# A change to a kernel

A Trainium2 kernel in raw Bass. Each change is traced through the code before it is run; then its result is given, and at the end why.

## The inputs

From the reference program:

~~~python
D_MODEL = 1024
BATCH = 1
SEQ = 512
DEPTH = 1
HEAD_DIM = 64
NSA_HEADS = 8
NSA_KV_GROUPS = 2
NSA_HPG = NSA_HEADS // NSA_KV_GROUPS
CMP_BLOCK = 32
CMP_STRIDE = 16
CMP_HIDDEN = 256
SEL_BLOCK = 64
SEL_TOPK = 16
NSA_WINDOW = 512
Q_BLOCK = 128
FORCE_SCORE = 1e6
DIL_GROUPS = ((128, 1), (512, 4), (2048, 16))
DIL_HPG = 4
DIL_HEADS = DIL_HPG * len(DIL_GROUPS)
DIL_BLOCK = 128
D_FF = -(-8 * D_MODEL // (3 * 256)) * 256
NSA_Q = NSA_HEADS * HEAD_DIM
NSA_KV = 3 * 2 * NSA_KV_GROUPS * HEAD_DIM
NSA_GATE = NSA_HEADS * 3
DIL_QKV = 3 * DIL_HEADS * HEAD_DIM
MERGE_GATE = 2 * D_MODEL
IN_SPLITS = tuple(int(c) for c in np.cumsum([NSA_Q, NSA_KV, NSA_GATE, DIL_QKV]))
D_IN = NSA_Q + NSA_KV + NSA_GATE + DIL_QKV + MERGE_GATE
NSA_OUT = NSA_HEADS * HEAD_DIM
DIL_OUT = DIL_HPG * HEAD_DIM
N_ALIBI = NSA_HEADS + DIL_HEADS
EPS = 1e-6
NEG_INF = -1e30
TINY = 1e-30
kernel_name = "hybrid_nsa_dilated_alibi_trunk"
_drawn_inputs = setup_inputs
def setup_inputs(seed: int = 0) -> dict:
    key = jax.random.key(seed)
    ks = jax.random.split(key, 16)
    def nrm(k, shape, fan):
        return jax.random.normal(k, shape, jnp.float32) * (fan ** -0.5)
    def gain(k, shape):
        return 1.0 + 0.01 * jax.random.normal(k, shape, jnp.float32)
    return {
        "x": jax.random.normal(ks[0], (BATCH, SEQ, D_MODEL), jnp.float32),
        "norm_mix": gain(ks[1], (DEPTH, D_MODEL)),
        "w_in": nrm(ks[2], (DEPTH, D_MODEL, D_IN), D_MODEL),
        "pe_k": 0.1 * jax.random.normal(ks[3], (DEPTH, CMP_BLOCK, HEAD_DIM), jnp.float32),
        "pe_v": 0.1 * jax.random.normal(ks[4], (DEPTH, CMP_BLOCK, HEAD_DIM), jnp.float32),
        "w_ck1": nrm(ks[5], (DEPTH, CMP_BLOCK * HEAD_DIM, CMP_HIDDEN), CMP_BLOCK * HEAD_DIM),
        "w_ck2": nrm(ks[6], (DEPTH, CMP_HIDDEN, HEAD_DIM), CMP_HIDDEN),
        "w_cv1": nrm(ks[7], (DEPTH, CMP_BLOCK * HEAD_DIM, CMP_HIDDEN), CMP_BLOCK * HEAD_DIM),
        "w_cv2": nrm(ks[8], (DEPTH, CMP_HIDDEN, HEAD_DIM), CMP_HIDDEN),
        "w_up_nsa": nrm(ks[9], (DEPTH, NSA_OUT, D_MODEL), NSA_OUT),
        "w_up_dil": nrm(ks[10], (DEPTH, DIL_OUT, D_MODEL), DIL_OUT),
        "w_out": nrm(ks[11], (DEPTH, D_MODEL, D_MODEL), D_MODEL),
        "norm_ffn": gain(ks[12], (DEPTH, D_MODEL)),
        "w_ffn_in": nrm(ks[13], (DEPTH, D_MODEL, 2 * D_FF), D_MODEL),
        "w_ffn_out": nrm(ks[14], (DEPTH, D_FF, D_MODEL), D_FF),
        "norm_final": gain(ks[15], (D_MODEL,)),
    }
def setup_inputs(seed=0):
    import zlib
    import numpy as np
    out = dict(_drawn_inputs(seed))
    spreads = {}
    factors = {'norm_mix': 8.0, 'pe_k': 8.0, 'pe_v': 10.514, 'norm_ffn': 33.077, 'norm_final': 32.717}
    for name, (base, spread) in spreads.items():
        noise = np.random.default_rng([zlib.crc32(name.encode()), seed]).standard_normal(out[name].shape)
        drawn = base * np.exp(spread * noise) if base else spread * noise
        out[name] = __import__('jax').numpy.asarray(drawn.astype(out[name].dtype))
    for name, factor in factors.items():
        out[name] = (out[name] * factor).astype(out[name].dtype)
    return out
~~~

## The kernel

This version passes the check below. Parts that the changes do not touch are left out, as marked.

~~~python
from contextlib import ExitStack
import concourse.bass as bass
from concourse import mybir
F32 = mybir.dt.float32
F32R = mybir.dt.float32r
I32 = mybir.dt.int32
ALU = mybir.AluOpType
ACT = mybir.ActivationFunctionType
AX = mybir.AxisListType
P = 128
D = 1024
S = 512
KC = D // P
TT = S // P
HD = 64
NH = 8
NG = 3
DIL = (1, 4, 16)
FF = 2816
FT = FF // P
CMP = 32
PP = 16
CH = 256
EPS = 1e-6
NEG = -1e30
TINY = 1e-30
QSCALE = HD ** -0.5
SLOPE = [2.0 ** (-8.0 * k / 20) for k in range(1, 21)]
SLOPE_DIL = [SLOPE[0:4], SLOPE[4:8], SLOPE[16:20]]
SLOPE_NSA = SLOPE[8:16]
C_Q, C_KC, C_KS, C_VS, C_KW, C_VW = 0, 512, 768, 896, 1024, 1152
C_QB, C_GM = 1304, 3608
VA_N = 280
U_CMP, U_QB, U_KB, U_VB, U_QA, U_KA, U_VA, U_GM, U_UP, U_WO, U_IN, U_OUT = 0, 1, 4, 7, 10, 12, 13, 14, 22, 26, 30, 52
N_UNITS = U_OUT + FT // 2
SLOT = KC * VA_N
TILES = [(u, a) for u in range(U_UP) for a in range(4 if u in (7, 8, 9, 13) else 2)]
FIRST_TILE = {u: TILES.index((u, 0)) for u in range(U_UP)}
LAST_TILE = {u: max(n for n, t in enumerate(TILES) if t[0] == u) for u in range(U_UP)}
Q_OFF = [0, 128, 384, 768]
S_PLACE = [(1, 384), (2, 0), (1, 0), (0, 0)]
K_OFF = [0, 512, 1024, 896]
K_PLACE = [(3, 0), (4, 0), (5, 0), (4, 384)]
B_OFF = [0, 128, 384, 640]
B_PLACE = [(1, 256), (0, 0), (0, 256), (1, 0)]
def schedule():
    jobs = [("tile", n) for n in range(FIRST_TILE[U_QB + 2] + 1)]
    jobs += [("cmp_hidden", 0), ("tile", FIRST_TILE[U_QB + 2] + 1), ("cmp_kv", 0)]
    jobs += [("tile", n) for n in range(FIRST_TILE[U_KB], FIRST_TILE[U_QA])]
    tile = iter(range(FIRST_TILE[U_QA], len(TILES)))
    for m in range(6):
        jobs += [("dil_scores", m), ("tile", next(tile))]
    jobs += [("tile", next(tile)), ("tile", next(tile)), ("dil_merge", 0), ("tile", next(tile)), ("tile", next(tile))]
    for m in range(6):
        jobs.append(("dil_turn", m))
        if m:
            jobs.append(("dil_out", m - 1))
        jobs.append(("dil_scores", 6 + m))
    jobs += [("dil_out", 5), ("dil_merge", 1), ("cmp_scores", 0), ("tile", next(tile)), ("dil_turn", 6),
             ("cmp_scale", 0), ("tile", next(tile)), ("dil_turn", 7), ("dil_out", 6), ("cmp_turn", 0)]
    for m in range(8, 12):
        jobs += [("dil_turn", m), ("dil_out", m - 1)]
    jobs += [("dil_out", 11)]
    for n in range(4 * 4):
        jobs.append(("scores", n))
        if n:
            jobs.append(("turn", n - 1))
        if n not in (4, 8, 12, 15):
            jobs.append(("tile", next(tile)))
        if n:
            jobs.append(("out", n - 1))
    jobs += [("turn", 15), ("tile", next(tile)), ("out", 15), ("tile", next(tile))]
    return jobs
SCHEDULE = schedule()
NSA_FROM = SCHEDULE.index(("scores", 0))
TILE_BANK = {}
for _at, (_job, _n) in enumerate(SCHEDULE):
    if _job == "tile":
        TILE_BANK[_n] = 4 + _n if _n < 2 else 7 if _at > NSA_FROM else 6 + _n % 2
def by_act(n):
    return U_VB <= TILES[n][0] < U_QA or TILES[n][0] == U_VA
def evac_count(n):
    return sum(by_act(v) == by_act(n) for v in range(LAST_TILE[U_CMP] + 1, n + 1))
# ... lines 84 to 93 left out
def raw_count(u):
    return 16 * sum(unit_parts(v)[0] for v in range(u % 2, u + 1, 2))
def trunk(nc, x, norm_mix, w_in, pe_k, pe_v, w_ck1, w_ck2, w_cv1, w_cv2, w_up_nsa, w_up_dil,
          w_out, norm_ffn, w_ffn_in, w_ffn_out, norm_final, out, scratch):
    with ExitStack() as ctx:
        def sem(name):
            return ctx.enter_context(nc.semaphore(name))
        def at(name, shape, offset, dt=F32):
            return nc.alloc_sbuf_tensor_at(name, [P, *shape], dt, offset=offset)
        A = BASE
        E = A + 32768
        Fo = E + 26624
        B = Fo + 10240
        C = B + 6 * 4 * SLOT
        Dd = C + 16384
        G = Dd + 36864
        H = G + 4 * 4400
# ... lines 111 to 114 left out
        qa = at("qa", [4, S], C)
        ka = at("ka", [2, S], C + 8192)
        va = at("va", [TT, 256], C + 12288)
# ... lines 118 to 125 left out
        dp = at("dil_p", [2, 1920], E)
        dbias = at("dil_bias", [4, 512], E + 15360)
        nbias = at("nsa_bias", [2, S], H + 14464)
        sp = at("probs", [2, 1280], E + 16384)
        cbias = at("cmp_bias", [TT, NH, CMP], H + 4096)
        yhi, ylo = (at(f"y_{k}", [6, S], E + o, F32R) for k, o in (("hi", 0), ("lo", 12288)))
        pt = at("probs_t", [2, 1280], Fo)
        ident = at("ident", [P], G)
        dist = at("dist", [S], G + 512, I32)
# ... lines 135 to 139 left out
        pc_t = at("pc_t", [2, S], G + 7168)
        hs = at("hs", [4, 2 * CMP], G + 11264)
        kc = at("kc", [2 * CMP], G + 12288)
        vc = at("vc", [2, HD], G + 12544)
        w2k = at("w2k", [2, 2, HD], G + 13056)
        w2v = at("w2v", [2, HD], G + 14080)
        crows = at("crows", [P], G + 14592)
# ... lines 147 to 164 left out
        ya = at("ya", [4, S], H)
# ... lines 166 to 180 left out
        ps = [ctx.enter_context(nc.psum_tensor(f"bank{i}", [P, 512], F32)) for i in range(8)]
# ... lines 182 to 192 left out
        tile_ready, tile_evac_act, tile_evac_dve = (sem(k) for k in ("tile_ready", "tile_evac_act", "tile_evac_dve"))
        gm_tanh = sem("gm_tanh")
        cmp_tile_ready, blk_ready, h_ready, h_tanh, hs_ready = (
            sem(k) for k in ("cmp_tile_ready", "blk_ready", "h_ready", "h_tanh", "hs_ready"))
        kv_ready, kv_evac = sem("kv_ready"), sem("kv_evac")
# ... lines 198 to 200 left out
        dp_ready, dt_ready, dt_evac_act, dt_evac_dve, do_ready, do_evac = (
            sem(k) for k in ("dp_ready", "dt_ready", "dt_evac_act", "dt_evac_dve", "do_ready", "do_evac"))
        cs_ready, cs_added, cs_sub, cs_exp, cp_ready, ct_ready, ct_evac = (
            sem(k) for k in ("cs_ready", "cs_added", "cs_sub", "cs_exp", "cp_ready", "ct_ready", "ct_evac"))
        gate_tanh, gate_ready = sem("gate_tanh"), sem("gate_ready")
        s_ready, s_max, s_exp, p_ready, t_ready, t_evac_act, t_evac_dve, o_ready, y_evac = (
            sem(k) for k in ("s_ready", "s_max", "s_exp", "p_ready", "t_ready", "t_evac_act", "t_evac_dve",
                             "o_ready", "y_evac"))
        y_hi, y_lo = sem("y_hi"), sem("y_lo")
        ab_ready, m_sum, m_hi, m_lo = (sem(k) for k in ("ab_ready", "m_sum", "m_hi", "m_lo"))
        wo_ready, x2_sum, x2_ss, h_turned, h_hi, h_lo = (
# ... lines 212 to 216 left out
        def slot_view(ring, u, k, n):
            return ring[u % 2][:, 0:k * n].rearrange("p (k n) -> p k n", k=k)
# ... lines 219 to 225 left out
            if u < U_IN - 1:
                return w_used, u - U_WO + 1
            return wo_ready, 2 * TT
        block = ctx.enter_context(nc.Block())
        @block.sync
        def _(sp_):
            w_in_v = w_in[0].rearrange("(k p) n -> p k n", p=P)
# ... lines 233 to 342 left out
        def _(pool):
            steps = [0]
            def link(ins):
                steps[0] += 1
                ins.then_inc(pool_step, 1)
                pool.wait_ge(pool_step, steps[0])
            link(pool.memset(ident[:], 0.0))
            pool.affine_select(out=ident[:], in_=ident[:], compare_op=ALU.not_equal, fill=1.0, base=0,
                               pattern=[[-1, P]], channel_multiplier=1).then_inc(consts_ready, 1)
            pool.iota(dist[:], [[-1, S]], base=384, channel_multiplier=1).then_inc(consts_ready, 1)
            link(pool.memset(cmask[:], 0.0))
            link(pool.affine_select(out=cmask[:], in_=cmask[:], compare_op=ALU.is_ge, fill=NEG, base=384,
                                    pattern=[[-1, S]], channel_multiplier=1))
            pool.affine_select(out=mask0[:], in_=cmask[:, 256:512], compare_op=ALU.is_ge, fill=NEG, base=0,
                               pattern=[[1, 256]], channel_multiplier=-1).then_inc(consts_ready, 1)
            pool.iota(distc[:], [[P, TT], [-16, CMP]], base=-31, channel_multiplier=1).then_inc(consts_ready, 1)
            link(pool.memset(maskc[:], 0.0))
            pool.affine_select(out=maskc[:], in_=maskc[:], compare_op=ALU.is_ge, fill=NEG, base=-31,
                               pattern=[[P, TT], [-16, CMP]], channel_multiplier=1).then_inc(consts_ready, 1)
        @block.scalar
        def _(act):
# ... lines 364 to 381 left out
            def turned_hi(k):
                act.wait_ge(n_turned, k + 1)
                act.activation(nhi[:, k, :], ps[k % 4][:], ACT.Copy, scale=cvec[:, k:k + 1]).then_inc(n_hi, 1)
# ... lines 385 to 394 left out
            def tile(n):
                u, a = TILES[n]
                if a == 0:
                    split_hi(u + 1)
                if u == U_CMP:
                    return
                b = ps[TILE_BANK[n]]
                if u >= U_GM:
                    act.wait_ge(tile_evac_dve, evac_count(n))
                    f = 2 * (u - U_GM) + a
                    act.activation(gm[:, f, :], gm[:, f, :], ACT.Tanh, scale=0.5).then_inc(gm_tanh, 1)
                elif by_act(n):
                    act.wait_ge(tile_ready, n - 1)
                    if u == U_VB:
                        act.wait_ge(r_in, 32)
                    if u == U_VA:
                        act.activation(gate[:, a, :], b[:, 256:VA_N], ACT.Tanh, scale=rhalf[:, 0, a:a + 1]).then_inc(gate_tanh, 1)
                    dst = va[:, a, :] if u == U_VA else vb[:, u - U_VB, a, :]
                    r_ = st[:, 3, a:a + 1] if u in (U_VB, U_VA) else rcol[:, a:a + 1]
                    act.activation(dst, b[:, 0:256], ACT.Copy, scale=r_).then_inc(tile_evac_act, 1)
            def compress():
                act.wait_ge(h_ready, 1)
                act.activation(th[:], ps[2][:, 0:256], ACT.Tanh, scale=0.5).then_inc(h_tanh, 1)
# ... lines 418 to 421 left out
            def nsa_exps(n):
                act.wait_ge(s_max, n + 1)
                exps(sp[:, n % 2, :], [(Q_OFF[i], Q_OFF[i] + P * (i + 1)) for i in range(TT)],
                     [ust[:, n % 2, 0, i:i + 1] for i in range(TT)],
                     [ust[:, n % 2, 1, i:i + 1] for i in range(TT)], s_exp)
            def y_split_hi(part):
                if part == 0:
                    act.wait_ge(do_evac, 12)
                    act.wait_ge(s_max, 16)
                    act.wait_ge(t_ready, 48)
                    act.copy(yhi[:, 4:6, :], yb[:]).then_inc(y_hi, 1)
                    act.wait_ge(y_evac, 3)
                    act.copy(yhi[:, 0:3, :], ya[:, 0:3, :]).then_inc(y_hi, 1)
                else:
                    act.wait_ge(y_evac, 4)
                    act.copy(yhi[:, 3, :], ya[:, 3, :]).then_inc(y_hi, 1)
            for job, n in SCHEDULE:
                if job == "tile":
# ... lines 440 to 451 left out
                elif job == "dil_turn":
                    act.wait_ge(dt_ready, 2 * n + 1)
                    if n >= 2:
                        act.wait_ge(do_ready, n - 1)
                    act.copy(pt[:, n % 2, 0:512], ps[2][:]).then_inc(dt_evac_act, 1)
                elif job == "cmp_scores":
                    act.wait_ge(cs_sub, 1)
                    act.activation(sc[:], sc[:], ACT.Exp).then_inc(cs_exp, 1)
                elif job == "cmp_turn":
                    for g in range(2):
                        act.wait_ge(ct_ready, g + 1)
                        act.copy(pc_t[:, g, :], ps[g][:]).then_inc(ct_evac, 1)
                elif job == "scores" and n == 0:
                    nsa_exps(0)
                elif job == "turn":
                    if n >= 2:
                        act.wait_ge(o_ready, n - 1)
                    act.wait_ge(t_ready, 3 * n + 1)
                    act.copy(pt[:, n % 2, 0:512], ps[3][:])
                    act.wait_ge(t_ready, 3 * n + 3)
                    act.copy(pt[:, n % 2, 1024:1280], ps[5][:, 0:256]).then_inc(t_evac_act, 1)
                    if n < 15:
                        nsa_exps(n + 1)
                    else:
                        y_split_hi(0)
                elif job == "out" and n % 4 == 3:
                    act.wait_ge(o_ready, n + 1)
                    act.copy(ya[:, n // 4, :], ps[6][:]).then_inc(y_evac, 1)
                    if n == 15:
                        y_split_hi(1)
            for f in range(KC):
                if f % 2 == 0:
                    split_hi(U_UP + f // 2 + 1)
                act.wait_ge(m_sum, f + 1)
                act.copy(mhi[:, f, :], mt[:, f % 2, 2, :]).then_inc(m_hi, 1)
            for u in range(U_WO + 1, U_IN + 1):
                split_hi(u)
# ... lines 489 to 532 left out
        def _(dve):
            steps = [0]
            def link(ins):
                steps[0] += 1
                ins.then_inc(dve_step, 1)
                dve.wait_ge(dve_step, steps[0])
            def split_lo(u):
                dve.wait_ge(hi_done, u + 1)
                n = unit_parts(u)[1]
                dve.tensor_tensor(wlo[u % 2][:, 0:n], raw[u % 2][:, 0:n], whi[u % 2][:, 0:n].bitcast(F32),
                                  ALU.subtract).then_inc(lo_done, 1)
# ... lines 544 to 578 left out
            def dil_bias():
                dve.wait_ge(consts_ready, 5)
                m2i = mask2[:].bitcast(I32)
                link(dve.tensor_scalar(m2i, dist[:, 384:512], 3, None, ALU.bitwise_and))
                link(dve.tensor_scalar(mask2[:], m2i, 0.0, NEG, ALU.is_gt, ALU.mult))
                link(dve.tensor_tensor(mask2[:], mask2[:], cmask[:, 384:512], ALU.add))
                for h in range(4):
                    for g, (a, b, mask) in enumerate(((0, 256, mask0[:]), (256, 384, cmask[:, 384:512]), (384, 512, mask2[:]))):
                        ins = dve.scalar_tensor_tensor(
                            out=dbias[:, h, a:b], in0=dist[:, 512 - (b - a):512],
                            scalar=-SLOPE_DIL[g][h] * min(DIL[g], 4), in1=mask, op0=ALU.mult, op1=ALU.add)
                link(ins)
            def cmp_bias():
                for h in range(NH):
                    ins = dve.scalar_tensor_tensor(out=cbias[:, :, h, :], in0=distc[:], scalar=-SLOPE_NSA[h],
                                                   in1=maskc[:], op0=ALU.mult, op1=ALU.add)
                link(ins)
            def nsa_bias(h):
                link(dve.scalar_tensor_tensor(out=nbias[:, h // 4, :], in0=dist[:], scalar=-SLOPE_NSA[h],
                                              in1=cmask[:], op0=ALU.mult, op1=ALU.add))
            def tile(n):
                u, a = TILES[n]
                if a == 0:
                    split_lo(u + 1)
                if u == U_CMP:
                    if a == 0:
                        link(dve.memset(blk[0][:], 0.0))
                        link(dve.memset(blk[1][:], 0.0))
                    dve.wait_ge(cmp_tile_ready, a + 1)
                    if a == 0:
                        dve.wait_ge(r_in, 32)
                    link(dve.tensor_tensor(ctmp[:, a, :], ps[4 + a][:], rrow[:], ALU.mult))
                    for g in range(2):
                        for s in range(2):
                            rows = slice(HD * s, HD * s + HD)
                            src = ctmp[HD * g:HD * g + HD, a, :].rearrange("p (c q s) -> p s q c", q=8, s=2)[:, s]
                            code = cvec[rows, 16 + PP * a:32 + PP * a].rearrange("p (b q) -> p b q", q=8)
                            for b in range(2):
                                ins = dve.tensor_tensor(
                                    blk[a][rows, 8 * b:8 * b + 8, g, 0:31], src[:, :, b:b + 31],
                                    code[:, b, :].unsqueeze(2).to_broadcast([HD, 8, 31]), ALU.add)
                    ins.then_inc(blk_ready, 1)
                elif u == U_VA:
                    dve.wait_ge(gate_tanh, a + 1)
                    dve.tensor_scalar(gate[:, a, :], gate[:, a, :], 0.5, 0.5, ALU.mult, ALU.add).then_inc(gate_ready, 1)
                elif not by_act(n):
                    dve.wait_ge(tile_ready, n - 1)
                    src, row = ps[TILE_BANK[n]][:], rrow[:]
                    if u < U_VB:
                        g = (u - U_QB) % 3
                        dst = (qb if u < U_KB else kb)[:, 2 * g + a, :]
                        if g:
                            dst = dst.rearrange("p (r t) -> p r t", r=4)
                            src, row = (v.rearrange("p (t r) -> p r t", r=4) for v in (src, row))
                    elif u < U_KA:
                        dst = qa[:, 2 * (u - U_QA) + a, :]
                    elif u == U_KA:
                        dst = ka[:, a, :]
                    else:
                        dst = gm[:, 2 * (u - U_GM) + a, :]
                    scale = QSCALE if u < U_KB or U_QA <= u < U_KA else 1.0
                    dve.scalar_tensor_tensor(out=dst, in0=src, scalar=scale, in1=row,
                                             op0=ALU.mult, op1=ALU.mult).then_inc(tile_evac_dve, 1)
            def compress():
                dve.wait_ge(h_tanh, 1)
                dve.scalar_tensor_tensor(out=hs[:].rearrange("p a b -> p (a b)"), in0=th[:], scalar=1.0,
                                         in1=ps[2][:, 0:256], op0=ALU.add, op1=ALU.mult).then_inc(hs_ready, 1)
            def cmp_kv():
                link(dve.memset(kc[:], 0.0))
                dve.wait_ge(kv_ready, 1)
                for g in range(2):
                    rows, cols = slice(HD * g, HD * g + HD), slice(CMP * g, CMP * g + CMP)
                    ins = dve.tensor_scalar(kc[rows, cols], ps[3][rows, cols], 0.5, None, ALU.mult)
                ins.then_inc(kv_evac, 1)
                dve.wait_ge(kv_ready, 2)
                dve.tensor_scalar(vc[:].rearrange("p g d -> p (g d)"), ps[3][:, 128:256], 0.5, None, ALU.mult).then_inc(kv_evac, 1)
                dil_bias()
                cmp_bias()
                nsa_bias(0)
                nsa_bias(4)
            def dil_scores(n):
                m = n % 6
                g, hh = m // 2, m % 2
                h = 2 * (n // 6) + hh
                dve.wait_ge(ds_ready, n + 1)
                if n >= 6:
                    dve.wait_ge(dt_ready, 2 * (n - 6) + 2)
                if n >= 2:
                    dve.wait_ge(ds_exp, n - 1)
# ... lines 668 to 753 left out
                link(dve.tensor_tensor(cst[:, 1].rearrange("p (i h) -> p i h", i=TT), c0, g0[:, :, :, 0], ALU.mult))
                dve.tensor_tensor(s3, s3, cst[:, 1].unsqueeze(2).to_broadcast([P, 32, CMP]),
                                  ALU.mult).then_inc(cp_ready, 1)
            def scores(n):
                j, b, g = n // 4, n // 2 % 2, n % 2
                h = j + 4 * g
                dve.wait_ge(s_ready, n + 1)
                if n == 0:
                    dve.wait_ge(dt_ready, 24)
                if n >= 2:
                    dve.wait_ge(t_ready, 3 * (n - 1))
                for i in range(TT):
                    bank, c = S_PLACE[i]
                    w = P * (i + 1)
                    ins = dve.tensor_tensor_reduce(
                        sp[:, n % 2, Q_OFF[i]:Q_OFF[i] + w], ps[bank][:, c:c + w], nbias[:, g, 384 - P * i:512],
                        1.0, NEG, ALU.add, ALU.max, umx[:, n % 2, i:i + 1])
                link(ins)
                dve.tensor_scalar(ust[:, n % 2, 0, :], umx[:, n % 2, :], -1.0, None, ALU.mult).then_inc(s_max, 1)
            def scale(n):
                j, b, g = n // 4, n // 2 % 2, n % 2
                h = j + 4 * g
                dve.wait_ge(s_exp, n + 1)
                link(dve.reciprocal(ust[:, n % 2, 2, :], ust[:, n % 2, 1, :]))
                link(dve.tensor_tensor(ust[:, n % 2, 3, :], ust[:, n % 2, 2, :], gate[:, :, 3 * h + 1 + b], ALU.mult))
                for i in range(TT):
                    q = sp[:, n % 2, Q_OFF[i]:Q_OFF[i] + P * (i + 1)]
                    ins = dve.tensor_scalar(q, q, ust[:, n % 2, 3, i:i + 1], None, ALU.mult)
                ins.then_inc(p_ready, 1)
            def turn(n):
                if n >= 2:
                    dve.wait_ge(o_ready, n - 1)
                dve.wait_ge(t_ready, 3 * n + 2)
                dve.tensor_copy(pt[:, n % 2, 512:1024], ps[4][:]).then_inc(t_evac_dve, 1)
            def y_split_lo(part):
                for k in ((0, 1), (2,))[part]:
                    a, b, src = ((4, 6, yb[:]), (0, 3, ya[:, 0:3, :]), (3, 4, ya[:, 3:4, :]))[k]
                    dve.wait_ge(y_hi, k + 1)
                    dve.tensor_tensor(ylo[:, a:b, :], src, yhi[:, a:b, :].bitcast(F32), ALU.subtract).then_inc(y_lo, 1)
            for job, n in SCHEDULE:
                if job == "tile":
# ... lines 795 to 818 left out
                        scale(n + 1)
                    else:
                        y_split_lo(0)
                elif job == "out" and n == 15:
                    y_split_lo(1)
                elif job == "out" and n % 4 in (1, 2) and n < 12:
                    nsa_bias(n // 4 + 1 + 4 * (n % 4 - 1))
            for f in range(KC):
                if f % 2 == 0:
                    split_lo(U_UP + f // 2 + 1)
                dve.wait_ge(ab_ready, f + 1)
                if f == 0:
                    dve.wait_ge(gm_tanh, 2 * KC)
                if f >= 2:
                    dve.wait_ge(m_hi, f - 1)
# ... lines 834 to 918 left out
        def _(pe):
            def split_product(dst, w, x_, start, stop):
                pe.matmul(dst, w[0], x_[0], start=start, stop=False)
                pe.matmul(dst, w[0], x_[1], start=False, stop=False)
                return pe.matmul(dst, w[1], x_[0], start=False, stop=stop)
# ... lines 924 to 944 left out
                return n_[:, k, :].rearrange("p (t r) -> p r t", r=4)[:, a]
            def tile_evacuated(n):
                pe.wait_ge(tile_evac_act if by_act(n) else tile_evac_dve, evac_count(n))
            def tile(n):
                u, a = TILES[n]
                if a == 0 and n:
                    pe.wait_ge(hi_done, u + 1)
                    pe.wait_ge(lo_done, u + 1)
                bank = TILE_BANK[n]
                before = [v for v in range(2, n) if TILE_BANK[v] == bank]
                if before:
                    tile_evacuated(before[-1])
                natural = U_VB <= u < U_QA or u == U_VA
                w = [slot_view(r, u, KC, VA_N if u == U_VA else 256) for r in (whi, wlo)]
                for k in range(KC):
                    if n == 0:
                        if k % 4 == 0:
                            pe.wait_ge(lo_done if k else first_lo, 1)
                        pe.wait_ge(n_lo, k + 1)
                        if k < 4:
                            turn_x(k + 4)
                    if natural:
                        g = 0 if u == U_VA else u - U_VB
                        cols = VA_N if u == U_VA else 256
                        ins = split_product(ps[bank][:, 0:cols], [token_cols(v, k, g, a) for v in (nhi, nlo)],
                                            [v[:, k, :] for v in w], k == 0, k == KC - 1)
                    else:
                        wk = [v[:, k, P * a:P * a + P] for v in w]
                        ins = split_product(ps[bank][:], wk, (nhi[:, k, :], nlo[:, k, :]), k == 0, k == KC - 1)
                ins.then_inc(cmp_tile_ready if u == U_CMP else tile_ready, 1)
            def compress():
                for kv in range(2):
                    pe.wait_ge(wck_in[kv], 16)
                    pe.wait_ge(blk_ready, kv + 1)
                    for m in range(2):
                        o = ps[2][:, 64 * (2 * kv + m):64 * (2 * kv + m) + 64]
                        for q in range(PP):
                            ins = pe.matmul(o, wck[kv][:, q, P * m:P * m + P], blk[kv][:, q].rearrange("p g c -> p (g c)"),
                                            start=(q == 0), stop=(q == PP - 1))
                ins.then_inc(h_ready, 1)
            def cmp_kv():
                pe.wait_ge(w2_in, 48)
                pe.wait_ge(hs_ready, 1)
                for m in range(2):
                    ins = pe.matmul(ps[3][:, 0:64], w2k[:, m].rearrange("p r d -> p (r d)"), hs[:, m, :],
                                    start=(m == 0), stop=(m == 1))
                ins.then_inc(kv_ready, 1)
                pe.wait_ge(kv_evac, 1)
                for g in range(2):
                    for r in range(4):
                        for m in range(2):
                            ins = pe.matmul(ps[3][32 * r:32 * r + 32, 128 + HD * g:128 + HD * g + HD],
                                            hs[:, 2 + m, CMP * g:CMP * g + CMP], w2v[:, m, :],
                                            start=(m == 0), stop=(m == 1))
                ins.then_inc(kv_ready, 1)
            def dil_scores(n):
                m = n % 6
                g, hh, t = m // 2, m % 2, n // 6
                tile_evacuated(LAST_TILE[U_KB + 2])
                if n:
                    pe.wait_ge(ds_max, n)
                rows = slice(HD * hh, HD * hh + HD)
                q, k = qb[rows, 2 * g + t, :], kb[rows, 2 * g + t, :]
                for i in range(TT):
                    lo = P * (i - 1) if g == 0 and i else P * i
                    bank, c = B_PLACE[i] if g == 0 else (0, P * i)
                    ins = pe.matmul(ps[bank][:, c:c + P * (i + 1) - lo], q[:, P * i:P * i + P], k[:, lo:P * (i + 1)],
                                    start=True, stop=True)
                ins.then_inc(ds_ready, 1)
# ... lines 1014 to 1068 left out
                                           sc[:, i, 4 * g:4 * g + 4, :].rearrange("p h n -> p (h n)"), ident[:])
                    ins.then_inc(ct_ready, 1)
            def scores(n):
                j, b, g = n // 4, n // 2 % 2, n % 2
                if n == 0:
                    pe.wait_ge(ct_evac, 2)
                else:
                    pe.wait_ge(s_max, n)
                rows = slice(HD * g, HD * g + HD)
                for i in range(TT):
                    bank, c = S_PLACE[i]
                    ins = pe.matmul(ps[bank][:, c:c + P * (i + 1)], qa[rows, j, P * i:P * i + P],
                                    ka[rows, b, 0:P * (i + 1)], start=True, stop=True)
                ins.then_inc(s_ready, 1)
            def turn(n):
                pe.wait_ge(p_ready, n + 1)
                if n:
                    pe.wait_ge(t_evac_act, n)
                    pe.wait_ge(t_evac_dve, n)
                else:
                    pe.wait_ge(do_evac, 12)
                for js in ((0,), (1, 3), (2,)):
                    for j in js:
                        bank, c = K_PLACE[j]
                        for i in range(j, TT):
                            a = Q_OFF[i] + P * j
                            ins = pe.transpose(ps[bank][:, c + P * (i - j):c + P * (i - j) + P],
                                               sp[:, n % 2, a:a + P], ident[:])
                    ins.then_inc(t_ready, 1)
            def out_(n):
                j, b, g = n // 4, n // 2 % 2, n % 2
                pe.wait_ge(t_evac_act, n + 1)
                pe.wait_ge(t_evac_dve, n + 1)
                rows = slice(HD * g, HD * g + HD)
                o = ps[6]
                if b == 0:
                    if n == 0:
                        tile_evacuated(max(v for v in TILE_BANK if TILE_BANK[v] == 6))
                    if n % 4 == 0 and n:
                        pe.wait_ge(y_evac, n // 4)
                    pe.matmul(o[rows, :], vc[CMP * j:CMP * j + CMP, g, :], pc_t[CMP * j:CMP * j + CMP, g, :],
                              start=True, stop=False)
                for k in range(TT):
                    ins = pe.matmul(o[rows, P * k:], va[:, k, 128 * b + HD * g:128 * b + HD * g + HD],
                                    pt[:, n % 2, K_OFF[k]:K_OFF[k] + P * (TT - k)],
                                    start=False, stop=(b == 1 and k == TT - 1))
                ins.then_inc(o_ready, 1)
            for job, n in SCHEDULE:
                if job == "tile":
                    tile(n)
                elif job == "cmp_hidden":
                    compress()
                elif job == "cmp_kv":
# ... lines 1122 to 1230 left out
BASE = 16512
_INS = ['x', 'norm_mix', 'w_in', 'pe_k', 'pe_v', 'w_ck1', 'w_ck2', 'w_cv1', 'w_cv2', 'w_up_nsa', 'w_up_dil',
        'w_out', 'norm_ffn', 'w_ffn_in', 'w_ffn_out', 'norm_final']
def kernel(**inputs):
# ... lines 1235 to 1240 left out
    for name in _INS:
        a = _np.ascontiguousarray(inputs[name])
        arrays[f"in_{name}_dram"] = a
        args.append(nc.dram_tensor(f"in_{name}_dram", a.shape, _mybir.dt.from_np(a.dtype), kind="ExternalInput").ap())
    args.append(nc.dram_tensor("out_0_dram", (1, S, D), F32, kind="ExternalOutput").ap())
    args.append([[nc.dram_tensor(f"scratch_{half}_{k}", (S, 4 if k < 2 else 2), F32, kind="Internal").ap()
                  for k in range(4)] for half in range(2)]
                + [[nc.dram_tensor(f"scratch_r{k}", (S,), F32, kind="Internal").ap() for k in range(2)]])
# ... lines 1249 to 1252 left out
~~~

## The check

Each version is built for the chip and then run in the instruction-level simulator with its race detector on. The run must end, and the outputs must be finite and agree with the reference within bounds. A version can fail by a data race, a semaphore race, a deadlock, NaN or inf, wrong values, a read of memory that it has not written, or a refusal by the build. The simulator fills memory that was never written with NaN and refuses most reads of bytes that still belong to an earlier tile.

## Change 1, to the kernel above

~~~diff
--- before.py
+++ after.py
@@ -41,8 +41,10 @@
 S_PLACE = [(1, 384), (2, 0), (1, 0), (0, 0)]
 K_OFF = [0, 512, 1024, 896]
 K_PLACE = [(3, 0), (4, 0), (5, 0), (4, 384)]
+T_CUTS = [(0, 512), (512, 1024), (1024, 1280)]
 B_OFF = [0, 128, 384, 640]
 B_PLACE = [(1, 256), (0, 0), (0, 256), (1, 0)]
+HALF_TILES = 22
 def schedule():
     jobs = [("tile", n) for n in range(FIRST_TILE[U_QB + 2] + 1)]
     jobs += [("cmp_hidden", 0), ("tile", FIRST_TILE[U_QB + 2] + 1), ("cmp_kv", 0)]
@@ -60,22 +62,34 @@
              ("cmp_scale", 0), ("tile", next(tile)), ("dil_turn", 7), ("dil_out", 6), ("cmp_turn", 0)]
     for m in range(8, 12):
         jobs += [("dil_turn", m), ("dil_out", m - 1)]
-    jobs += [("dil_out", 11)]
-    for n in range(4 * 4):
+    jobs += [("dil_out", 11), ("split_k", 0), ("split_q", 0), ("tile", next(tile))]
+    filled = 0
+    for n in range(2 * NH):
         jobs.append(("scores", n))
         if n:
             jobs.append(("turn", n - 1))
-        if n not in (4, 8, 12, 15):
-            jobs.append(("tile", next(tile)))
+        while filled < HALF_TILES * (n + 1) // (2 * NH):
+            filled += 1
+            if filled % 2:
+                part = next(tile)
+                jobs.append(("tile_begin", part))
+            else:
+                jobs.append(("tile", part))
         if n:
             jobs.append(("out", n - 1))
+        if n % 2 == 0 and n < 2 * NH - 2:
+            jobs.append(("split_q", n // 2 + 1))
+        if n in (0, 6, 7):
+            jobs.append(("split_k", (1, 2, 3)[(0, 6, 7).index(n)]))
+        if n in (0, 1, 7, 8):
+            jobs.append(("split_v", (0, 1, 2, 3)[(0, 1, 7, 8).index(n)]))
     jobs += [("turn", 15), ("tile", next(tile)), ("out", 15), ("tile", next(tile))]
     return jobs
 SCHEDULE = schedule()
 NSA_FROM = SCHEDULE.index(("scores", 0))
 TILE_BANK = {}
 for _at, (_job, _n) in enumerate(SCHEDULE):
-    if _job == "tile":
+    if _job in ("tile", "tile_begin") and _n not in TILE_BANK:
         TILE_BANK[_n] = 4 + _n if _n < 2 else 7 if _at > NSA_FROM else 6 + _n % 2
 def by_act(n):
     return U_VB <= TILES[n][0] < U_QA or TILES[n][0] == U_VA
@@ -126,6 +140,12 @@
         dp = at("dil_p", [2, 1920], E)
         dbias = at("dil_bias", [4, 512], E + 15360)
         nbias = at("nsa_bias", [2, S], H + 14464)
+        qst = at("q_stack", [2, S], E + 8192, F32R)
+        kst = at("k_stack", [2, 2, S], E, F32R)
+        vst = [at(f"v_stack{b}", [TT, 192], o, F32R)
+               for b, o in enumerate((Dd + 32768, G + 11264))]
+        ytmp = at("y_tmp", [S], E + 12288)
+        pthi, ptlo = (at(f"probs_t_{k}", [1280], Fo + o, F32R) for k, o in (("hi", 0), ("lo", 5120)))
         sp = at("probs", [2, 1280], E + 16384)
         cbias = at("cmp_bias", [TT, NH, CMP], H + 4096)
         yhi, ylo = (at(f"y_{k}", [6, S], E + o, F32R) for k, o in (("hi", 0), ("lo", 12288)))
@@ -140,7 +160,7 @@
         pc_t = at("pc_t", [2, S], G + 7168)
         hs = at("hs", [4, 2 * CMP], G + 11264)
         kc = at("kc", [2 * CMP], G + 12288)
-        vc = at("vc", [2, HD], G + 12544)
+        vc = at("vc", [2, 2 * HD], G + 4608)
         w2k = at("w2k", [2, 2, HD], G + 13056)
         w2v = at("w2v", [2, HD], G + 14080)
         crows = at("crows", [P], G + 14592)
@@ -203,9 +223,10 @@
         cs_ready, cs_added, cs_sub, cs_exp, cp_ready, ct_ready, ct_evac = (
             sem(k) for k in ("cs_ready", "cs_added", "cs_sub", "cs_exp", "cp_ready", "ct_ready", "ct_evac"))
         gate_tanh, gate_ready = sem("gate_tanh"), sem("gate_ready")
-        s_ready, s_max, s_exp, p_ready, t_ready, t_evac_act, t_evac_dve, o_ready, y_evac = (
-            sem(k) for k in ("s_ready", "s_max", "s_exp", "p_ready", "t_ready", "t_evac_act", "t_evac_dve",
-                             "o_ready", "y_evac"))
+        s_ready, s_max, s_exp, p_ready, t_ready, t_hi, t_lo, o_ready, y_half, y_evac = (
+            sem(k) for k in ("s_ready", "s_max", "s_exp", "p_ready", "t_ready", "t_hi", "t_lo",
+                             "o_ready", "y_half", "y_evac"))
+        q_hi, q_lo, k_hi, k_lo, v_hi, v_lo = (sem(k) for k in ("q_hi", "q_lo", "k_hi", "k_lo", "v_hi", "v_lo"))
         y_hi, y_lo = sem("y_hi"), sem("y_lo")
         ab_ready, m_sum, m_hi, m_lo = (sem(k) for k in ("ab_ready", "m_sum", "m_hi", "m_lo"))
         wo_ready, x2_sum, x2_ss, h_turned, h_hi, h_lo = (
@@ -226,6 +247,10 @@
             if u < U_IN - 1:
                 return w_used, u - U_WO + 1
             return wo_ready, 2 * TT
+        def rows_of(g):
+            return slice(HD * g, HD * g + HD)
+        def v_columns(b, g):
+            return va[:, :, 128 * b + HD * g:128 * b + HD * g + HD]
         block = ctx.enter_context(nc.Block())
         @block.sync
         def _(sp_):
@@ -430,10 +455,10 @@
                     act.wait_ge(s_max, 16)
                     act.wait_ge(t_ready, 48)
                     act.copy(yhi[:, 4:6, :], yb[:]).then_inc(y_hi, 1)
-                    act.wait_ge(y_evac, 3)
+                    act.wait_ge(y_evac, 7)
                     act.copy(yhi[:, 0:3, :], ya[:, 0:3, :]).then_inc(y_hi, 1)
                 else:
-                    act.wait_ge(y_evac, 4)
+                    act.wait_ge(y_evac, 8)
                     act.copy(yhi[:, 3, :], ya[:, 3, :]).then_inc(y_hi, 1)
             for job, n in SCHEDULE:
                 if job == "tile":
@@ -461,22 +486,46 @@
                     for g in range(2):
                         act.wait_ge(ct_ready, g + 1)
                         act.copy(pc_t[:, g, :], ps[g][:]).then_inc(ct_evac, 1)
+                elif job == "split_q":
+                    if n >= 2:
+                        act.wait_ge(s_ready, 2 * n - 2)
+                    else:
+                        act.wait_ge(dt_ready, 24)
+                    rows = rows_of(n // 4)
+                    act.copy(qst[rows, n % 2, :], qa[rows, n % 4, :]).then_inc(q_hi, 1)
+                elif job == "split_k":
+                    if n >= 2:
+                        act.wait_ge(s_ready, 5 + n)
+                    else:
+                        act.wait_ge(dt_ready, 24)
+                    for half in range(2):
+                        ins = act.copy(kst[rows_of(half), n % 2, 0, :], ka[rows_of(n // 2), n % 2, :])
+                    ins.then_inc(k_hi, 1)
+                elif job == "split_v":
+                    if n >= 2:
+                        act.wait_ge(o_ready, 5 + n)
+                    else:
+                        act.wait_ge(do_ready, 12)
+                    act.copy(vst[n % 2][:, :, HD:2 * HD], v_columns(n % 2, n // 2)).then_inc(v_hi, 1)
                 elif job == "scores" and n == 0:
                     nsa_exps(0)
                 elif job == "turn":
-                    if n >= 2:
-                        act.wait_ge(o_ready, n - 1)
-                    act.wait_ge(t_ready, 3 * n + 1)
-                    act.copy(pt[:, n % 2, 0:512], ps[3][:])
-                    act.wait_ge(t_ready, 3 * n + 3)
-                    act.copy(pt[:, n % 2, 1024:1280], ps[5][:, 0:256]).then_inc(t_evac_act, 1)
+                    if n:
+                        act.wait_ge(o_ready, n)
+                    else:
+                        act.wait_ge(do_ready, 12)
+                    for k, (a, b) in enumerate(T_CUTS):
+                        act.wait_ge(t_ready, 3 * n + k + 1)
+                        act.copy(pthi[:, a:b], ps[3 + k][:, 0:b - a]).then_inc(t_hi, 1)
                     if n < 15:
                         nsa_exps(n + 1)
                     else:
                         y_split_hi(0)
-                elif job == "out" and n % 4 == 3:
+                elif job == "out" and n % 2:
                     act.wait_ge(o_ready, n + 1)
-                    act.copy(ya[:, n // 4, :], ps[6][:]).then_inc(y_evac, 1)
+                    if n > 1:
+                        act.wait_ge(y_evac, n // 2)
+                    act.copy(ytmp[0:HD, :], ps[6][HD:P, :]).then_inc(y_half, 1)
                     if n == 15:
                         y_split_hi(1)
             for f in range(KC):
@@ -594,7 +643,7 @@
                                                    in1=maskc[:], op0=ALU.mult, op1=ALU.add)
                 link(ins)
             def nsa_bias(h):
-                link(dve.scalar_tensor_tensor(out=nbias[:, h // 4, :], in0=dist[:], scalar=-SLOPE_NSA[h],
+                link(dve.scalar_tensor_tensor(out=nbias[:, h % 2, :], in0=dist[:], scalar=-SLOPE_NSA[h],
                                               in1=cmask[:], op0=ALU.mult, op1=ALU.add))
             def tile(n):
                 u, a = TILES[n]
@@ -643,19 +692,20 @@
                 dve.wait_ge(h_tanh, 1)
                 dve.scalar_tensor_tensor(out=hs[:].rearrange("p a b -> p (a b)"), in0=th[:], scalar=1.0,
                                          in1=ps[2][:, 0:256], op0=ALU.add, op1=ALU.mult).then_inc(hs_ready, 1)
+                dil_bias()
+                cmp_bias()
+                nsa_bias(0)
+                nsa_bias(1)
             def cmp_kv():
                 link(dve.memset(kc[:], 0.0))
+                link(dve.memset(vc[:], 0.0))
                 dve.wait_ge(kv_ready, 1)
                 for g in range(2):
                     rows, cols = slice(HD * g, HD * g + HD), slice(CMP * g, CMP * g + CMP)
                     ins = dve.tensor_scalar(kc[rows, cols], ps[3][rows, cols], 0.5, None, ALU.mult)
                 ins.then_inc(kv_evac, 1)
                 dve.wait_ge(kv_ready, 2)
-                dve.tensor_scalar(vc[:].rearrange("p g d -> p (g d)"), ps[3][:, 128:256], 0.5, None, ALU.mult).then_inc(kv_evac, 1)
-                dil_bias()
-                cmp_bias()
-                nsa_bias(0)
-                nsa_bias(4)
+                dve.tensor_scalar(vc[:, :, 0:HD], ps[3][:, 128:256].rearrange("p (g d) -> p g d", g=2), 0.5, None, ALU.mult).then_inc(kv_evac, 1)
             def dil_scores(n):
                 m = n % 6
                 g, hh = m // 2, m % 2
@@ -754,9 +804,27 @@
                 link(dve.tensor_tensor(cst[:, 1].rearrange("p (i h) -> p i h", i=TT), c0, g0[:, :, :, 0], ALU.mult))
                 dve.tensor_tensor(s3, s3, cst[:, 1].unsqueeze(2).to_broadcast([P, 32, CMP]),
                                   ALU.mult).then_inc(cp_ready, 1)
+            def split_q(h):
+                rows, others = rows_of(h // 4), rows_of(1 - h // 4)
+                dve.wait_ge(q_hi, h + 1)
+                dve.tensor_tensor(qst[others, h % 2, :], qa[rows, h % 4, :], qst[rows, h % 2, :].bitcast(F32),
+                                  ALU.subtract).then_inc(q_lo, 1)
+            def split_k(m):
+                rows = rows_of(m // 2)
+                dve.wait_ge(k_hi, m + 1)
+                for half in range(2):
+                    ins = dve.tensor_tensor(kst[rows_of(half), m % 2, 1, :], ka[rows, m % 2, :],
+                                            kst[rows, m % 2, 0, :].bitcast(F32), ALU.subtract)
+                ins.then_inc(k_lo, 1)
+            def split_v(m):
+                v = vst[m % 2]
+                dve.wait_ge(v_hi, m + 1)
+                if m < 2:
+                    dve.tensor_tensor(v[:, :, 2 * HD:], ident[:, 0:HD].unsqueeze(1).to_broadcast([P, TT, HD]),
+                                      ident[:, 0:HD].unsqueeze(1).to_broadcast([P, TT, HD]), ALU.subtract)
+                dve.tensor_tensor(v[:, :, 0:HD], v_columns(m % 2, m // 2), v[:, :, HD:2 * HD].bitcast(F32),
+                                  ALU.subtract).then_inc(v_lo, 1)
             def scores(n):
-                j, b, g = n // 4, n // 2 % 2, n % 2
-                h = j + 4 * g
                 dve.wait_ge(s_ready, n + 1)
                 if n == 0:
                     dve.wait_ge(dt_ready, 24)
@@ -766,13 +834,12 @@
                     bank, c = S_PLACE[i]
                     w = P * (i + 1)
                     ins = dve.tensor_tensor_reduce(
-                        sp[:, n % 2, Q_OFF[i]:Q_OFF[i] + w], ps[bank][:, c:c + w], nbias[:, g, 384 - P * i:512],
+                        sp[:, n % 2, Q_OFF[i]:Q_OFF[i] + w], ps[bank][:, c:c + w], nbias[:, n // 2 % 2, 384 - P * i:512],
                         1.0, NEG, ALU.add, ALU.max, umx[:, n % 2, i:i + 1])
                 link(ins)
                 dve.tensor_scalar(ust[:, n % 2, 0, :], umx[:, n % 2, :], -1.0, None, ALU.mult).then_inc(s_max, 1)
             def scale(n):
-                j, b, g = n // 4, n // 2 % 2, n % 2
-                h = j + 4 * g
+                h, b = n // 2, n % 2
                 dve.wait_ge(s_exp, n + 1)
                 link(dve.reciprocal(ust[:, n % 2, 2, :], ust[:, n % 2, 1, :]))
                 link(dve.tensor_tensor(ust[:, n % 2, 3, :], ust[:, n % 2, 2, :], gate[:, :, 3 * h + 1 + b], ALU.mult))
@@ -781,10 +848,13 @@
                     ins = dve.tensor_scalar(q, q, ust[:, n % 2, 3, i:i + 1], None, ALU.mult)
                 ins.then_inc(p_ready, 1)
             def turn(n):
-                if n >= 2:
-                    dve.wait_ge(o_ready, n - 1)
-                dve.wait_ge(t_ready, 3 * n + 2)
-                dve.tensor_copy(pt[:, n % 2, 512:1024], ps[4][:]).then_inc(t_evac_dve, 1)
+                for k, (a, b) in enumerate(T_CUTS):
+                    dve.wait_ge(t_hi, 3 * n + k + 1)
+                    dve.tensor_tensor(ptlo[:, a:b], ps[3 + k][:, 0:b - a], pthi[:, a:b].bitcast(F32),
+                                      ALU.subtract).then_inc(t_lo, 1)
+            def head_out(h):
+                dve.wait_ge(y_half, h + 1)
+                dve.tensor_tensor(ya[rows_of(h // 4), h % 4, :], ps[6][0:HD, :], ytmp[0:HD, :], ALU.add).then_inc(y_evac, 1)
             def y_split_lo(part):
                 for k in ((0, 1), (2,))[part]:
                     a, b, src = ((4, 6, yb[:]), (0, 3, ya[:, 0:3, :]), (3, 4, ya[:, 3:4, :]))[k]
@@ -819,10 +889,18 @@
                         scale(n + 1)
                     else:
                         y_split_lo(0)
-                elif job == "out" and n == 15:
-                    y_split_lo(1)
-                elif job == "out" and n % 4 in (1, 2) and n < 12:
-                    nsa_bias(n // 4 + 1 + 4 * (n % 4 - 1))
+                elif job == "out" and n % 2:
+                    head_out(n // 2)
+                    if n == 15:
+                        y_split_lo(1)
+                    elif n < 12:
+                        nsa_bias(n // 2 + 2)
+                elif job == "split_q":
+                    split_q(n)
+                elif job == "split_k":
+                    split_k(n)
+                elif job == "split_v":
+                    split_v(n)
             for f in range(KC):
                 if f % 2 == 0:
                     split_lo(U_UP + f // 2 + 1)
@@ -945,7 +1023,7 @@
                 return n_[:, k, :].rearrange("p (t r) -> p r t", r=4)[:, a]
             def tile_evacuated(n):
                 pe.wait_ge(tile_evac_act if by_act(n) else tile_evac_dve, evac_count(n))
-            def tile(n):
+            def tile(n, chunks):
                 u, a = TILES[n]
                 if a == 0 and n:
                     pe.wait_ge(hi_done, u + 1)
@@ -956,7 +1034,7 @@
                     tile_evacuated(before[-1])
                 natural = U_VB <= u < U_QA or u == U_VA
                 w = [slot_view(r, u, KC, VA_N if u == U_VA else 256) for r in (whi, wlo)]
-                for k in range(KC):
+                for k in chunks:
                     if n == 0:
                         if k % 4 == 0:
                             pe.wait_ge(lo_done if k else first_lo, 1)
@@ -971,7 +1049,8 @@
                     else:
                         wk = [v[:, k, P * a:P * a + P] for v in w]
                         ins = split_product(ps[bank][:], wk, (nhi[:, k, :], nlo[:, k, :]), k == 0, k == KC - 1)
-                ins.then_inc(cmp_tile_ready if u == U_CMP else tile_ready, 1)
+                if k == KC - 1:
+                    ins.then_inc(cmp_tile_ready if u == U_CMP else tile_ready, 1)
             def compress():
                 for kv in range(2):
                     pe.wait_ge(wck_in[kv], 16)
@@ -1069,22 +1148,24 @@
                                            sc[:, i, 4 * g:4 * g + 4, :].rearrange("p h n -> p (h n)"), ident[:])
                     ins.then_inc(ct_ready, 1)
             def scores(n):
-                j, b, g = n // 4, n // 2 % 2, n % 2
+                h, b = n // 2, n % 2
                 if n == 0:
                     pe.wait_ge(ct_evac, 2)
                 else:
                     pe.wait_ge(s_max, n)
-                rows = slice(HD * g, HD * g + HD)
+                pe.wait_ge(q_lo, h + 1)
+                pe.wait_ge(k_lo, 2 * (h // 4) + b + 1)
                 for i in range(TT):
                     bank, c = S_PLACE[i]
-                    ins = pe.matmul(ps[bank][:, c:c + P * (i + 1)], qa[rows, j, P * i:P * i + P],
-                                    ka[rows, b, 0:P * (i + 1)], start=True, stop=True)
+                    w = P * (i + 1)
+                    for k in range(2):
+                        ins = pe.matmul(ps[bank][:, c:c + w], qst[:, h % 2, P * i:P * i + P], kst[:, b, k, 0:w],
+                                        start=(k == 0), stop=(k == 1))
                 ins.then_inc(s_ready, 1)
             def turn(n):
                 pe.wait_ge(p_ready, n + 1)
                 if n:
-                    pe.wait_ge(t_evac_act, n)
-                    pe.wait_ge(t_evac_dve, n)
+                    pe.wait_ge(t_lo, 3 * n)
                 else:
                     pe.wait_ge(do_evac, 12)
                 for js in ((0,), (1, 3), (2,)):
@@ -1096,26 +1177,30 @@
                                                sp[:, n % 2, a:a + P], ident[:])
                     ins.then_inc(t_ready, 1)
             def out_(n):
-                j, b, g = n // 4, n // 2 % 2, n % 2
-                pe.wait_ge(t_evac_act, n + 1)
-                pe.wait_ge(t_evac_dve, n + 1)
-                rows = slice(HD * g, HD * g + HD)
+                h, b = n // 2, n % 2
+                g, j = h // 4, h % 4
                 o = ps[6]
                 if b == 0:
                     if n == 0:
                         tile_evacuated(max(v for v in TILE_BANK if TILE_BANK[v] == 6))
-                    if n % 4 == 0 and n:
-                        pe.wait_ge(y_evac, n // 4)
-                    pe.matmul(o[rows, :], vc[CMP * j:CMP * j + CMP, g, :], pc_t[CMP * j:CMP * j + CMP, g, :],
+                    else:
+                        pe.wait_ge(y_evac, h)
+                    pe.matmul(o[:], vc[CMP * j:CMP * j + CMP, g, :], pc_t[CMP * j:CMP * j + CMP, g, :],
                               start=True, stop=False)
+                pe.wait_ge(t_lo, 3 * n + 3)
+                pe.wait_ge(v_lo, 2 * g + b + 1)
                 for k in range(TT):
-                    ins = pe.matmul(o[rows, P * k:], va[:, k, 128 * b + HD * g:128 * b + HD * g + HD],
-                                    pt[:, n % 2, K_OFF[k]:K_OFF[k] + P * (TT - k)],
-                                    start=False, stop=(b == 1 and k == TT - 1))
+                    for c, p_ in ((0, pthi), (HD, ptlo)):
+                        ins = pe.matmul(o[:, P * k:], vst[b][:, k, c:c + P], p_[:, K_OFF[k]:K_OFF[k] + P * (TT - k)],
+                                        start=False, stop=(b == 1 and k == TT - 1 and c == HD))
                 ins.then_inc(o_ready, 1)
+            begun = None
             for job, n in SCHEDULE:
-                if job == "tile":
-                    tile(n)
+                if job == "tile_begin":
+                    tile(n, range(KC // 2))
+                    begun = n
+                elif job == "tile":
+                    tile(n, range(KC // 2 if n == begun else 0, KC))
                 elif job == "cmp_hidden":
                     compress()
                 elif job == "cmp_kv":
~~~

### Trace

1. The diff in order.
 - `T_CUTS` and `HALF_TILES` are added. `schedule()` gains `split_k/q/v` and `tile_begin`; `TILE_BANK` also takes `tile_begin`.
 - New buffers: `qst` E+8192, `kst` E, `vst` Dd+32768 and G+11264, `ytmp` E+12288, `pthi`/`ptlo` Fo and Fo+5120. `vc` moves to G+4608 and doubles.
 - Semaphores: `t_evac_*` are replaced by `t_hi`, `t_lo`; new are `y_half` and `q/k/v_hi/lo`.
 - ACT: split jobs, three `pthi` copies per turn, `ytmp` on odd outs, `y_evac` waits of 7 and 8.
 - DVE: `nbias` slot h%2; `dil_bias`, `cmp_bias`, `nsa_bias` move into `compress`; split subtractions; `ptlo`; `head_out`.
 - PE: `tile(n, chunks)`; stacked `scores`; `out_` into all 128 rows of bank 6.

2. Tile count. `TILES` has 18·2 + 4·4 = 52 entries and U_QA starts at tile 26. The jobs before the loop take 26–31, 32–35, 36 and 37, and the new one takes 38. The loop's 22 halves take 11 tiles, 39–49. The tail takes 50 and 51. The iterator ends exactly. Tile 38 falls before `scores 0`, so it gets bank 6; 39 onward get bank 7.

3. Half tiles. `tile_begin` runs k 0–3 and `tile` runs 4–7, with `tile_ready` raised only at k = 7. Between the halves PE writes banks 0–6 only, so the has_written bits of bank 7 survive. Tile 40 (u=16, a=0) begins needing `hi_done` 17; unit 16 is split in ACT's job for tile 38 (u=15, a=0), earlier. No cycle.

4. `qst` and `kst`. They cover E..E+12288, inside `dp` (E..E+15360). The first writes wait `dt_ready, 24`, the last transposes out of `dp`. `split_q(h)` for h≥2 waits `s_ready, 2h-2`: scores of head h−2 are numbers 2h−4 and 2h−3, so the count is right. `split_k(2)` waits 7 (score 6 was the last b=0 reader of group 0) and `split_k(3)` waits 8. Score 8 needs `k_lo` 3, issued in loop n=6. The product is (qhi+qlo)·khi + (qhi+qlo)·klo, complete. Each start/stop pair finishes before the next group starts in bank 1.

5. `nbias`. `scores(n)` reads slot n//2%2. Out 1 comes after scores 2 in the list and writes h=2 into slot 0, last read by scores 1; scores 4 reads it next. Out 11 writes h=7 into slot 1 while scores 12 used slot 0. This closes.

6. Moved `vc`. G+4608..5632: does it land on something live? The declarations between `dist` and `pc_t` are left out. `cmask` (2048 B) and `mask0` (1024 B) would fit there, and `dil_bias`, the printed reader of `mask0`, now ends with `link(ins)` before `link(dve.memset(vc[:], 0.0))`. Nothing printed contradicts the placement. The zeroed columns 64–127 make the first `out_` matmul write zeros in rows 64–127.

7. `vst`. Columns are [lo | hi | 0]. `split_v` 0 and 1 wait `do_ready, 12`; 2 and 3 wait `o_ready` 7 and 8, after outs 6 and 7. G+11264..14336 covers `hs`, `kc`, `w2k` and part of `w2v`, all used by the compression stage long before. With c=0, `pthi` gives lo·pthi in rows 0–63 and hi·pthi in rows 64–127. With c=64, `ptlo` gives hi·ptlo in rows 0–63 and zero below. So rows 64–127 of bank 6 hold the main part of the head's output.

8. `pthi`/`ptlo`. ACT turn n waits `o_ready, n`, so out n−1 has read the old pair. PE turn n waits `t_lo, 3n`. `out_` n waits `t_lo, 3n+3`. For n=0, 1 and 15 the counts are 3, 6 and 48. DVE takes one PSUM input in `ptlo` and one in `head_out`. Legal.

9. `ytmp`. It is [S] fp32 at E+12288..14336, partitions 0–63 used. Who else owns those bytes? Among the printed buffers, `dp`, dead after `dt_ready` 24, and `ylo`: `(("hi", 0), ("lo", 12288))` with [6, S], so `ylo[:, 0, :]` is exactly E+12288..14336. When is `ylo[:, 0]` written? In `y_split_lo(0)`, which does k = 0 and 1, the second being `(0, 3, ya[:, 0:3, :])`. DVE runs it at job `turn 15`, after `y_hi` 2. `ytmp` is written for the last time at job `out 15`, after that in the list: `act.copy(ytmp[0:HD, :], ps[6][HD:P, :])`.

10. Is the order of these two writes fixed? ACT's copy waits `o_ready, 16` and `y_evac, 7`. `o_ready` 16 rests on `t_lo` 48, which DVE raises before `y_split_lo(0)`, so that alone leaves the two unordered. But between turn 15 and out 15 stands tile 50, a gate tile (u=21). ACT's `tile` waits `act.wait_ge(tile_evac_dve, evac_count(n))`, and DVE raises that count in its own tile 50, later in its queue than `y_split_lo(0)`. The Trainium skill's PSUM page calls the VectorE queue strict FIFO. ACT's dispatch line for tiles lies in a left-out part, but the printed `gm_tanh` wait of `2 * KC` needs all 16 of these calls. So `ylo[:, 0]` is written first and the `ytmp` copy follows it, ordered.

11. What remains in `ylo[:, 0]`? Does anything rewrite it? `y_split_lo(1)` writes only `ylo[:, 3:4]`. `head_out(7)` reads `ytmp` into `ya[64:128, 3]` and does not restore `ylo`. The up-projection's lines are left out, but `ylo` is the low half of y, whose `y_lo` counts gate it, and the third count comes only after `y_hi` 3, after the overwrite. So in rows 0–63 of chunk 0 the low part of head 0 has become the main part of head 7's output (hi·pthi plus nothing else). The low part should be around the rounding residue of `yhi`.

12. Size of the effect. The NSA output entering `w_up_nsa` has head 0 replaced by head 0 + head 7, finite and of ordinary magnitude. One of eight heads is off by about its own size for every token, far above a rounding bound. No NaN arises.

13. Other users of the overlap. `ylo[:, 1:3]` is E+14336..18432, clear of `ytmp`. `yhi` takes the bytes of `qst` and `kst` only after `s_max` 16. Earlier `ytmp` writes (outs 1–13) are ordered by `y_evac, n//2` against the previous `head_out`, and precede any `ylo` write. `bank 6` is rewritten only after `y_evac, h`.

14. Weighing. The buffer overlap of `ytmp` with `ylo[:, 0]` is certain on every schedule, and tile 50's wait orders the two writes, so it should show as a wrong result rather than an unordered access. A race report stays the second possibility, through unprinted lines around the moved bias work. The forecast is finite but wrong outputs.

Verdict before the run: it gives wrong values (chance of passing: 4 in 100).

### Result

The version failed with a data race.

~~~text
RaceCondition: Single-core race (core 0)
READ(y_lo_83) without proper synchronization with prior op WRITE(y_tmp_77) which is Activation instruction #283, but this READ is only synchronized with Activation instructions through #281.
Prior Instruction I-938 : ACT TensorCopy wait:S[y_evac]>=7 out=[dt.float32@y_tmp_77_set:[[512, 64], [1, 512]]] in=[dt.float32@bank6_set+32768:[[512, 64], [1, 512]]]  update:S[y_half]++1
Current Instruction I-4801 :  PE Matmult out=[dt.float32@bank0_set:[[512, 128], [1, 512]]] in=[dt.float32r@y_lo_83_set:[[3072, 128], [1, 512]], dt.float32r@w_hi0_53_set:[[2240, 128], [1, 128]]] start_tensor_calc=False stop_tensor_calc=False tile_size=(128, 128) tile_position=(0, 0) 
~~~

## Trying a fix

The message sets a PE matmul that reads `ylo` against the ACT copy into `ytmp` that waits `y_evac` 7, which is the copy of `out` 15. That read is ordered only through Activation #281, while the copy is #283. Steps 9 and 11 find the shared bytes: `ytmp` at E+12288 is exactly `ylo[:, 0, :]`. The trace's tile 50 argument orders the two writes, but step 11 wrongly holds every read back until the third `y_lo` count. PE likely reads chunk 0 after the second count, with nothing ordering the copy of `out` 15. The declaration of `ytmp` set this off. A repair must give the half sum bytes that `ylo` does not own. The head's own rows of `ya` serve: ACT writes one half there, and DVE adds the other in place.

~~~diff
--- before.py
+++ after.py
@@ -145,5 +145,4 @@
         vst = [at(f"v_stack{b}", [TT, 192], o, F32R)
                for b, o in enumerate((Dd + 32768, G + 11264))]
-        ytmp = at("y_tmp", [S], E + 12288)
         pthi, ptlo = (at(f"probs_t_{k}", [1280], Fo + o, F32R) for k, o in (("hi", 0), ("lo", 5120)))
         sp = at("probs", [2, 1280], E + 16384)
@@ -526,5 +525,5 @@
                     if n > 1:
                         act.wait_ge(y_evac, n // 2)
-                    act.copy(ytmp[0:HD, :], ps[6][HD:P, :]).then_inc(y_half, 1)
+                    act.copy(ya[rows_of(n // 8), n // 2 % 4, :], ps[6][rows_of(1 - n // 8), :]).then_inc(y_half, 1)
                     if n == 15:
                         y_split_hi(1)
@@ -855,5 +854,6 @@
             def head_out(h):
                 dve.wait_ge(y_half, h + 1)
-                dve.tensor_tensor(ya[rows_of(h // 4), h % 4, :], ps[6][0:HD, :], ytmp[0:HD, :], ALU.add).then_inc(y_evac, 1)
+                y = ya[rows_of(h // 4), h % 4, :]
+                dve.tensor_tensor(y, ps[6][rows_of(h // 4), :], y, ALU.add).then_inc(y_evac, 1)
             def y_split_lo(part):
                 for k in ((0, 1), (2,))[part]:
~~~

No late write into `ylo` remains. Each head has its own rows and chunk of `ya`; `y_half` orders the DVE addition, and `y_evac` 7 and 8 still gate the split reads. Both addends start on the same partition, and both halves of bank 6 enter the sum for either group. The counts are unchanged. The risk is an older owner of the first `ya` bytes, now written by ACT after `o_ready` 2, or a hidden fault in left-out lines. A pass is likely. Chance of passing: 82 in 100.

The patched version passed the check.

The passing run confirms that the message's race is gone and that the in-place sum agrees with the reference; the patched version was not run on a chip. It is a cure: the half sums no longer touch `ylo`, and the change's split products stay. `act.wait_ge(y_evac, n // 2)` guarded reuse of the scratch buffer and could go, with or without the patch, since PE's `y_evac, h` wait before each head already implies it. PE's wait on the second count was a guess. The try's "must" is too strong: filling chunks 0 to 2 of `ylo` only after `head_out(7)` would also order the copy before the fill and so before the read (not run).

## Why change 1 failed

The rule, from the report and the shared bytes: a read must be ordered with every write to its bytes, whatever name the write used. Before the change, ACT copied bank 6 straight into `ya`, so no scratch write could fall inside `ylo`.

A chip would be harmed: the Trainium skill's overview says engines synchronise only through semaphores, so PE may read head 7's half in place of head 0's low part (not run).

The trace in hindsight. Step 9 found the right overlap, and step 10 ordered the two writes correctly. Step 11 went wrong: "`ylo` is the low half of y, whose `y_lo` counts gate it, and the third count comes only after `y_hi` 3, after the overwrite". The third count does come after the overwrite, but the step took every read to wait for that count, and it never listed the reader of chunk 0 as a third party to the bytes.

The printed code points the other way. `y_split_lo` raises `y_lo` in three pieces, and chunks 0 to 2 are complete at the second, raised at `turn` 15, before the copy at `out` 15. A reader that starts on that count has no order with the copy.

For a read released by the second count, step 12's damage therefore depends on timing. In step 14 the overlap is indeed certain, but "so it should show as a wrong result rather than an unordered access" is false. It looked for a possible race in the moved bias work, not between PE and ACT. The recounts of steps 2 (52 tiles), 4 (`s_ready`) and 8 (`t_lo`) hold.

To carry over. When a new scratch buffer shares bytes with a buffer that is filled in counted parts, end its last use before the part that shares its bytes is filled, or begin to use it only after that part's last reader is done. A write in between spoils the part if the reader is ordered after it, and is a race if a reader released by an early count has no order with it.
